# A change to a kernel

A Trainium2 kernel in Tile. Each change is traced through the code before it is run; then its result is given, and at the end why.

## The inputs

From the reference program:

~~~python
D_MODEL = 1024
BATCH = 1
SEQ = 512
DEPTH = 2
RW_HEADS = 8
RW_HEAD_DIM = 64
RW_WIDTH = RW_HEADS * RW_HEAD_DIM
RW_DECAY_LORA = 64
RW_ICLR_LORA = 64
RW_GATE_LORA = 128
RW_COLS = 3 * RW_WIDTH + RW_DECAY_LORA + RW_ICLR_LORA + RW_GATE_LORA
RW_GN_EPS = 64e-5
DA_HEADS = 4
DA_HEAD_DIM = 64
DA_WIDTH = DA_HEADS * 2 * DA_HEAD_DIM
DA_COLS = 3 * DA_WIDTH
DA_BLOCK = 128
GD_HEADS = 4
GD_HEAD_DIM = 128
GD_WIDTH = GD_HEADS * GD_HEAD_DIM
GD_CONV = 4
GD_CHUNK = 64
GD_COLS = 3 * GD_WIDTH + 2 * GD_HEADS + GD_WIDTH
N_BRANCH = 3
BRANCH_WIDTH = 512
GATE_COLS = N_BRANCH * D_MODEL
IN_COLS = RW_COLS + DA_COLS + GD_COLS + GATE_COLS
D_FF = 2816
ALPHA = (2.0 * DEPTH) ** 0.25
BETA = (8.0 * DEPTH) ** -0.25
kernel_name = "hybrid_rwkv7_diffattn_gdn_macaron_deepnorm"
F32 = jnp.float32
~~~

The reference program's inputs, by name, type and shape:

~~~text
x: float32 [1, 512, 1024]
ffn1_w_in: float32 [2, 1024, 5632]
ffn1_w_out: float32 [2, 2816, 1024]
ln1_g: float32 [2, 1024]
ln1_b: float32 [2, 1024]
mix_w_in: float32 [2, 1024, 8456]
rw_shift_mu: float32 [2, 1792]
rw_w0: float32 [2, 512]
rw_w_up: float32 [2, 64, 512]
rw_a0: float32 [2, 512]
rw_a_up: float32 [2, 64, 512]
rw_g_up: float32 [2, 128, 512]
rw_k_k: float32 [2, 512]
rw_k_a: float32 [2, 512]
rw_r_k: float32 [2, 8, 64]
rw_ln_g: float32 [2, 512]
rw_ln_b: float32 [2, 512]
da_lam_q1: float32 [2, 64]
da_lam_k1: float32 [2, 64]
da_lam_q2: float32 [2, 64]
da_lam_k2: float32 [2, 64]
da_norm_g: float32 [2, 128]
gd_conv_w: float32 [2, 4, 1536]
gd_a_log: float32 [2, 4]
gd_dt_bias: float32 [2, 4]
gd_norm_g: float32 [2, 128]
mix_w_branch: float32 [2, 3, 512, 1024]
mix_w_out: float32 [2, 1024, 1024]
ln2_g: float32 [2, 1024]
ln2_b: float32 [2, 1024]
ffn2_w_in: float32 [2, 1024, 5632]
ffn2_w_out: float32 [2, 2816, 1024]
ln3_g: float32 [2, 1024]
ln3_b: float32 [2, 1024]
~~~

## The kernel

This version passes the check below. Parts that the changes do not touch are left out, as marked.

~~~python
import math
from collections import deque
from contextlib import ExitStack
import concourse.bass as bass
import concourse.tile as tile
from concourse import mybir
from concourse._compat import with_exitstack
F32 = mybir.dt.float32
F32R = mybir.dt.float32r
I32 = mybir.dt.int32
ACTF = mybir.ActivationFunctionType
ALU = mybir.AluOpType
AX = mybir.AxisListType
D = 1024
T = 512
NT = T // 128
KD = D // 128
DEPTH = 2
DFF = 2816
NF = DFF // 128
RWW = 512
RW_COLS = 1792
# ... lines 23 to 25 left out
ALPHA = (2.0 * DEPTH) ** 0.25
LN_EPS = 1e-5
GN_EPS = 64e-5
GROUPS = [(0, 6), (6, 12), (12, 18), (18, 22)]
EARLY = 3
ORDER = []
for _c in "RDRDRRDGGDGG":
    _n = "RDG".index(_c)
    ORDER.append((_n, sum(n == _n for n, _ in ORDER)))
UNIT_COLS = [lambda h: [128 * c for c in (h, 4 + h, 8 + h)],
             lambda h: [DA0 + 128 * c for c in (h, 4 + h, 8 + h)],
             lambda h: [GD0 + 128 * c for c in (4 + h, h, 8 + h)] + [GD0 + 1544 + 128 * h]]
EWF = 3
AB = 1
AHEAD = 2
LOADED = 1
BLK = 8 * (16 * 128 + 16)
WIDTH = 4
CAP = 1300.0
PJB = 3
T2B = 50
WRB = 4
WPB = 3
class Queue:
    def __init__(self, eng, cost, est):
        self.eng, self.cost, self.est, self.t = eng, cost, est, 0.0
        self.last, self.inorder = None, False
    def __getattr__(self, op):
        f = getattr(self.eng, op)
        def call(*args, **kw):
            r = f(*args, **kw)
            self.est.log(self, op, args, kw)
            self.order(r.ins)
            return r
        return call
    def order(self, ins):
        if self.inorder and self.last is not None:
            self.est.tc.add_manual_dep(ins, self.last.name, mybir.DependencyInfo(
                mybir.DependencyClass.NoSync, mybir.DependencyReason.DATA), reason="order")
        self.last = ins
class Estimate:
    WAIT = 120.0
    def __init__(self, tc):
        nc = tc.nc
        self.tc = tc
        q = lambda eng, cost: Queue(eng, cost, self)
        self.nc, self.ready, self.stage = nc, {}, 0.0
        self.tensor = q(nc.tensor, self.c_pe)
        self.vector = q(nc.vector, lambda op, n, k: 70 + n * (0.52 if op in ("tensor_scalar", "tensor_copy") else 1.04))
        self.scalar = q(nc.scalar, self.c_act)
        self.gpsimd = q(nc.gpsimd, lambda op, n, k: 600 + 150 * n if k.get("op") == ALU.pow else 150 + 2.1 * n)
        self.sync = q(nc.sync, None)
        self.pe = self.tensor
        self.queues = (self.tensor, self.vector, self.scalar, self.gpsimd)
    @staticmethod
    def free(ap):
        n = 1
        for d in ap.shape[1:]:
            n *= d
        return n
    def c_pe(self, op, n, k):
        m = k["out"].shape[0]
        if op == "transpose":
            return 107
        if k["rhs"].dtype == F32R:
            return n / 2.4 / (1 if m > 32 else 4)
        return max(107, n / 0.6) / (1 if m > 64 else 1.7 if m > 32 else 2.7)
    def c_act(self, op, n, k):
        return 80 + n / 1.2 + (94 if any(hasattr(k.get(x), "tensor") for x in ("scale", "bias")) else 0)
# ... lines 95 to 111 left out
class Net:
    def __init__(self, ctx, tc, a):
# ... lines 114 to 117 left out
        pool = lambda name, bufs, **k: ctx.enter_context(tc.tile_pool(name=name, bufs=bufs, **k))
# ... lines 119 to 123 left out
        self.smp = pool("sm", 2)
        self.prm = pool("prm", 1)
        self.ps = pool("ps", 8 - PJB, space=bass.MemoryType.PSUM)
        self.consts()
    def t2(self, shape=(128, 512), dt=F32, name="t2"):
        return self.t2p.tile(list(shape), dt, tag="t2", name=name)
    def psum(self, shape=(128, 512), name="ps"):
        return self.ps.tile(list(shape), F32, tag="ps", name=name)
    def sm(self, n, name, bufs=None):
        return self.smp.tile([128, n], F32, tag=name, name=name, bufs=bufs)
    def m128(self, name):
        return self.smp.tile([128, 128], F32, tag="m", name=name, bufs=12)
    def mm(self, out, lhsT, rhs, **kw):
        return self.nc.tensor.matmul(out, lhsT, rhs, **kw)
    def tr(self, out, in_, ident):
        return self.nc.tensor.transpose(out, in_, ident)
    def consts(self):
        nc, c = self.nc, self.const
        P = 128
        self.ones = c.tile([P, P], F32, name="ones")
        nc.gpsimd.memset(self.ones, 1.0)
        self.ident = c.tile([P, P], F32, name="ident")
        nc.gpsimd.affine_select(out=self.ident, in_=self.ones, pattern=[[-1, P]], compare_op=ALU.is_equal,
                                fill=0.0, base=0, channel_multiplier=1)
        self.eps_t = {}
        self.wlast = None
    def more_consts(self):
        nc, c = self.nc, self.const
        P = 128
        def tri(name, sign, base):
            m = c.tile([P, P], F32, name=name)
            nc.gpsimd.affine_select(out=m, in_=self.ones, pattern=[[-sign, P]], compare_op=ALU.is_ge,
                                    fill=0.0, base=base, channel_multiplier=sign)
            return m
        self.m_gt = tri("m_gt", 1, -1)
        self.m_le = tri("m_le", -1, 0)
        self.r_gt, self.r_le = (c.tile([P, P], F32R, name=n) for n in ("r_gt", "r_le"))
        nc.gpsimd.tensor_copy(out=self.r_gt, in_=self.m_gt)
        nc.gpsimd.tensor_copy(out=self.r_le, in_=self.m_le)
        self.r_id = c.tile([P, P], F32R, name="r_id")
        nc.gpsimd.tensor_copy(out=self.r_id, in_=self.ident)
        self.neg = c.tile([P, 2, 2, P], F32R, name="neg")
# ... lines 166 to 169 left out
        def pair(name, src, r0):
            m = c.tile([P, P], F32, name=name)
            nc.gpsimd.tensor_copy(out=m, in_=src)
            nc.gpsimd.memset(m[r0:r0 + 64, 64 - r0:128 - r0], 0.0)
            return m
        self.b_gt = pair("b_gt", self.m_gt, 64)
        self.m3 = c.tile([P, 3, 64], F32, name="m3")
# ... lines 177 to 181 left out
        self.bd = c.tile([P, P], F32, name="bd")
# ... lines 183 to 185 left out
        b, nb = 16, P // 32
        self.lev = c.tile([P, P], F32, name="lev")
# ... lines 188 to 197 left out
        for _ in range(3):
# ... lines 199 to 203 left out
        self.ndist = c.tile([P, 512], F32, name="ndist")
# ... lines 205 to 208 left out
        self.mhalf = c.tile([P, 16], F32, name="mhalf")
        nc.gpsimd.memset(self.mhalf, -0.5)
    def bc(self, m, n):
        return m[:, None, :].to_broadcast([128, n, m.shape[-1]])
# ... lines 213 to 225 left out
    def w(self):
        self.ahead(AHEAD + 1)
        return self.ready.popleft()
    def ahead(self, n, split=True):
        while self.plan and len(self.ready) + len(self.raw) < n + LOADED:
            self.raw.append(self.load(*self.plan.popleft()))
        while split and self.raw and len(self.ready) < n:
            self.ready.append(self.parts(*self.raw.popleft()))
    def load(self, src, nk):
        raw = self.wrp.tile([128, 1024], F32, tag="wr", name="wr")[:, 0:nk * src.shape[1]]
        self.nc.sync.dma_start(out=raw.rearrange("p (k c) -> p k c", k=nk), in_=src.rearrange("(k p) c -> p k c", p=128))
        return raw, nk
    def parts(self, raw, nk, early=False):
        nc = self.nc
        n = raw.shape[-1]
        if n == 32 * KD:
            raw = raw.rearrange("p (k c) -> p k c", k=nk)[:, :, 0:8]
            w = self.wp.tile([128, 1024], F32R, tag="wh", name="wab")[:, 0:16 * KD].rearrange("p (k c) -> p k c", k=nk)
# ... lines 244 to 248 left out
        else:
            hi, lo = ([self.wp.tile([128, 1024], F32R, tag=t, name=t)[:, 0:n]] for t in ("wh", "wl"))
# ... lines 251 to 256 left out
    def plan_col(self, wd, c0):
        (self.plan if self.nearly >= EARLY else self.first).append((wd[:, c0:c0 + 128], 8))
        self.nearly += 1
    def plan_out(self, wd, k0, n):
        for half in range(2):
            for kp in range(0, n, 2):
                self.plan.append((wd[(k0 + kp) * 128:(k0 + kp + 2) * 128, 512 * half:512 * half + 512], 2))
    def plan_ffn(self, w_in, w_out):
        self.nearly = 0
        for g0, g1 in GROUPS:
            for j in range(g0, g1):
                self.plan_col(w_in, 128 * j)
                self.plan_col(w_in, DFF + 128 * j)
            self.plan_out(w_out, g0, g1 - g0)
# ... lines 271 to 286 left out
    def mm3(self, out, lh, rh, first, last):
        nc = self.nc
        self.mm(out, lh[0], rh[0], start=first, stop=False)
        self.mm(out, lh[0], rh[1], start=False, stop=False)
        self.mm(out, lh[1], rh[0], start=False, stop=last)
    def split(self, src, name):
        nc = self.nc
        hi = self.t2(dt=F32R, name=name + "h")
        lo = self.t2(dt=F32R, name=name + "l")
        nc.scalar.copy(out=hi, in_=src)
        nc.vector.tensor_tensor(out=lo, in0=src, in1=hi.bitcast(F32), op=ALU.subtract)
        return hi, lo
    HALF = (slice(0, 64), slice(64, 128))
    def halves(self, src, out, scale=1.0):
        nc = self.nc
        for h in range(2):
            a, b = self.HALF[h], self.HALF[1 - h]
            nc.scalar.activation(out=out[h][a], in_=src[a], func=ACTF.Copy, scale=scale)
            nc.vector.scalar_tensor_tensor(out=out[h][b], in0=src[a], scalar=scale, in1=out[h][a].bitcast(F32),
                                           op0=ALU.mult, op1=ALU.subtract)
        return out
    def twice(self, src, name):
        nc = self.nc
        hi = [self.t2(dt=F32R, name=name) for _ in range(2)]
        lo = self.t2(dt=F32R, name=name)
        for h in range(2):
            a, b = self.HALF[h], self.HALF[1 - h]
            nc.scalar.copy(out=hi[h][a], in_=src[a])
            nc.scalar.copy(out=hi[h][b], in_=src[a])
            nc.vector.tensor_tensor(out=lo[a], in0=src[a], in1=hi[h][a].bitcast(F32), op=ALU.subtract)
        return hi, lo
    def mm64(self, out, l, r, h, cl, cr):
        a = self.HALF[h]
        self.mm(out, l[h][:, cl], r[0][h][:, cr], start=True, stop=False)
        self.mm(out, l[h][a, cl], r[1][a, cr], start=False, stop=True)
    def load_lnp(self, g, b):
        t = []
        for s in (g, b):
            for j in range(2):
                r = self.t2(name="lnp")
                self.nc.sync.dma_start(out=r, in_=s[None, 512 * j:512 * j + 512].to_broadcast([128, 512]))
                t.append(r)
        return t
# ... lines 330 to 336 left out
        rs = self.sm(2, "lnrs")
# ... lines 338 to 352 left out
    def new_xT(self):
        self.xTh = self.xp.tile([128, KD, T], F32R, tag="xTh", name="xTh")
        self.xTl = self.xp.tile([128, KD, T], F32R, tag="xTl", name="xTl")
    def transpose_x(self, tt, xt):
        nc = self.nc
        for j in range(2):
            p = self.psum(name="xtp")
            for k in range(4):
                self.tr(p[:, 128 * k:128 * k + 128], xt[j][:, 128 * k:128 * k + 128], self.ident)
            pv = p.rearrange("p (k t) -> p k t", k=4)
            hi = self.xTh[:, 4 * j:4 * j + 4, 128 * tt:128 * tt + 128]
            lo = self.xTl[:, 4 * j:4 * j + 4, 128 * tt:128 * tt + 128]
            nc.scalar.copy(out=hi, in_=pv)
            nc.vector.tensor_tensor(out=lo, in0=pv, in1=hi.bitcast(F32), op=ALU.subtract)
    def proj(self, name="pj"):
        if self.early:
            return self.early.popleft()
        wc = self.w()
        p = self.ps.tile([128, 512], F32, tag="pj", name=name, bufs=PJB)
        for k in range(KD):
            self.mm3(p, (wc[0][k], wc[1][k]), (self.xTh[:, k, :], self.xTl[:, k, :]), k == 0, k == KD - 1)
            if k % 2:
                yield
        return p
    def early_w(self):
        self.ew = [self.parts(*self.load(*self.first.popleft()), early=True) for _ in range(min(EARLY, len(self.first)))]
    def early_proj(self, half):
        s = slice(256 * half, 256 * half + 256)
        for i, wc in enumerate(self.ew):
            if half == 0:
                self.early.append(self.ps.tile([128, 512], F32, tag="pj", name="pe", bufs=PJB))
            for k in range(KD):
                self.mm3(self.early[i][:, s], (wc[0][k], wc[1][k]), (self.xTh[:, k, s], self.xTl[:, k, s]),
                         k == 0, k == KD - 1)
            yield
    def early_all(self, ready):
        g = self.early_proj(0)
        for tt in (2, 3):
            next(g)
            self.transpose_x(tt, ready[tt])
        self.ahead(AHEAD)
        for h in (g, self.early_proj(1)):
            for _ in h:
                pass
        self.ew = []
    @staticmethod
    def last(gen):
        while True:
            try:
                next(gen)
            except StopIteration as e:
                return e.value
    def evict(self, ps, scale, acc, tt, half):
        nc = self.nc
        if acc[tt][half] is None:
            xs = self.t2(name="x")
            nc.sync.dma_start(out=xs, in_=self.res[128 * tt:128 * tt + 128, 512 * half:512 * half + 512])
            acc[tt][half] = xs
        xs = acc[tt][half]
        nc.vector.scalar_tensor_tensor(out=xs, in0=ps, scalar=scale, in1=xs, op0=ALU.mult, op1=ALU.add)
# ... lines 413 to 425 left out
    def last_w(self):
        self.ahead(2)
        w = [[self.ready.popleft() for _ in range(2)]]
        self.ahead(2, False)
        w.append([self.parts(*self.raw.popleft(), early=True) for _ in range(2)])
        return w
# ... lines 432 to 441 left out
        for tt in range(NT):
# ... lines 443 to 483 left out
        def load(tt):
            for j in range(2):
                self.nc.sync.dma_start(out=xt[tt][j], in_=x[128 * tt:128 * tt + 128, 512 * j:512 * j + 512])
# ... lines 487 to 492 left out
        for tt in (2, 3):
# ... lines 494 to 496 left out
        for _ in range(5):
            self.mm(p[:, 0:128], self.ident, self.ident, start=True, stop=True)
        for tt in range(2):
# ... lines 500 to 504 left out
    def params(self, l):
# ... lines 506 to 509 left out
        def put(name, ap):
            nonlocal r
            n = ap.shape[0]
            nc.sync.dma_start(out=rows[r:r + n, :], in_=ap)
            col[name] = r
            r += n
# ... lines 516 to 525 left out
        pt = self.prm.tile([128, 128], F32, tag="pt", name="pt")
        nc.vector.tensor_copy(out=pt, in_=p)
        P = {k: (lambda c0: (lambda j=0: pt[:, c0 + j:c0 + j + 1]))(c) for k, c in col.items()}
        dv = self.prm.tile([128, 32], F32, tag="dv", name="dv")
        dcol = {}
        n = 0
        def derive(name, src, cnt, s1, s2):
            nonlocal n
            c = col[src]
            nc.vector.tensor_scalar(out=dv[:, n:n + cnt], in0=pt[:, c:c + cnt], scalar1=s1, scalar2=s2,
                                    op0=ALU.mult, op1=ALU.add)
            P[name] = (lambda c0: (lambda j=0: dv[:, c0 + j:c0 + j + 1]))(n)
            n += cnt
# ... lines 539 to 552 left out
        self.lora = self.halves(lora, [self.prm.tile([128, RWW], F32R, tag=f"lora{e}", name="lora") for e in range(2)])
        self.gup = [self.prm.tile([128, RWW], F32R, tag=f"gup{e}", name="gup") for e in range(2)]
        nc.scalar.copy(out=self.gup[0], in_=gup)
# ... lines 556 to 560 left out
        ls = self.prm.tile([128, 3], F32, tag="ls", name="ls")
# ... lines 562 to 566 left out
        self.dtb = self.prm.tile([128, 4], F32, tag="dtb", name="dtb")
        self.nea = self.prm.tile([128, 4], F32, tag="nea", name="nea")
# ... lines 569 to 572 left out
    def inverse(self, Ls, whole):
        nc = self.nc
        n = len(Ls)
        r4 = lambda t: t.rearrange("p (n i) -> p n i", n=4)
# ... lines 577 to 582 left out
        B = self.t2((128, 2, 16, 16), name="LX")
# ... lines 584 to 593 left out
        for i in range(15):
            if i % 4 == 3:
                yield
            if i == 7:
                for L in Ls:
                    mLs.append(self.t2(name="imL"))
                    nc.gpsimd.tensor_tensor(out=r4(mLs[-1]), in0=r4(L), in1=self.bc(self.lev, 4), op=ALU.mult)
            m = 15 - i
            t = Tb[:, 0:m * (i + 1)].rearrange("p (a b) -> p a b", a=m)
            nc.vector.tensor_tensor(out=t, in0=Lb[:, i + 1:16, i:i + 1].to_broadcast([32 * n, m, i + 1]),
                                    in1=Xb[:, i:i + 1, 0:i + 1].to_broadcast([32 * n, m, i + 1]), op=ALU.mult)
            nc.vector.tensor_tensor(out=Xb[:, i + 1:16, 0:i + 1], in0=Xb[:, i + 1:16, 0:i + 1], in1=t, op=ALU.subtract)
        nc.sync.dma_start(out=diag(Xd), in_=Xb)
        yield
        X = [self.t2(name="iX") for _ in Ls]
        for e in range(n):
            nc.sync.dma_start(out=r4(X[e]), in_=full(Xd, e))
        yield
        Z = [self.t2(name="iZ") for _ in Ls]
        for e in range(n):
            nc.vector.transpose(out=Z[e], in_=X[e])
        for e in range(n):
            mL = mLs[e]
            p = self.psum(name="ip")
            for b in range(4):
                self.mm(blk(p, b), blk(mL, b), blk(Z[e], b), start=True, stop=True)
            nc.scalar.copy(out=mL, in_=p)
            yield
            pz = self.psum(name="ip")
# ... lines 623 to 625 left out
            nc.vector.transpose(out=X[e], in_=Z[e])
            yield
        for w, at in ((32, (0, 64)),) + (((64, (0,)),) if whole else ()):
            for e in range(n):
                L4, X4, Z4 = r4(Ls[e]), r4(X[e]), r4(Z[e])
                pt = self.t2((128, 4, w), name="ipt")
                ps = []
                for a in at:
                    p = self.psum((128, 4, w), name="ip")
                    for b in range(4):
                        self.mm(p[a:a + w, b, :], L4[a + w:a + 2 * w, b, a:a + w], Z4[a + w:a + 2 * w, b, a + w:a + 2 * w],
                                start=True, stop=True)
                    nc.scalar.copy(out=pt[a:a + w], in_=p[a:a + w])
                yield
                for a in at:
                    p = self.psum((128, 4, w), name="ip")
                    for b in range(4):
                        self.mm(p[a:a + w, b, :], X4[a:a + w, b, a:a + w], pt[a:a + w, b, :], start=True, stop=True)
                    nc.vector.tensor_scalar(out=Z4[a:a + w, :, a + w:a + 2 * w], in0=p[a:a + w], scalar1=-1.0,
                                            scalar2=None, op0=ALU.mult)
                if whole and w == 32:
                    p = self.psum((128, 4, w), name="ip")
                    for b in range(4):
                        self.mm(p[w:2 * w, b, :], pt[0:w, b, :], X4[0:w, b, 0:w], start=True, stop=True)
                    nc.scalar.activation(out=X4[w:2 * w, :, 0:w], in_=p[w:2 * w], func=ACTF.Copy, scale=-1.0)
                yield
        return Z
    def shift(self, p, j):
        nc = self.nc
        t = self.t2(name="sh")
        nc.scalar.activation(out=t, in_=p, func=ACTF.Identity, scale=self.P["omu"](j))
        nc.vector.scalar_tensor_tensor(out=t[:, 1:T], in0=p[:, 0:T - 1], scalar=self.P["mu"](j), in1=t[:, 1:T],
                                       op0=ALU.mult, op1=ALU.add)
        return t
    def rw_col(self, j):
        return self.shift((yield from self.proj()), j)
    def rw_lora(self):
        nc = self.nc
        t = yield from self.rw_col(12)
        nc.scalar.activation(out=t[0:64, :], in_=t[0:64, :], func=ACTF.Tanh)
        self.wdad = self.twice(t, "wdad")
        t = yield from self.rw_col(13)
        nc.scalar.activation(out=t, in_=t, func=ACTF.Tanh, scale=0.5)
        nc.vector.tensor_scalar(out=t, in0=t, scalar1=0.5, scalar2=0.5, op0=ALU.mult, op1=ALU.add)
        self.gd = self.split(t, "gd")
    def tok4(self, src, name):
        p = self.psum(name="tk")
        for tt in range(NT):
            self.tr(p[:, 128 * tt:128 * tt + 128], src[:, 128 * tt:128 * tt + 128], self.ident)
        t = self.t2((128, 4, 128), name=name)
        self.nc.scalar.copy(out=t.rearrange("p a b -> p (a b)"), in_=p)
        return t
    def rw_pair(self, j, r, k, v):
        nc, P, t2 = self.nc, self.P, self.t2
        TT = nc.vector.tensor_tensor
        STT = nc.vector.scalar_tensor_tensor
        cw = -math.exp(-0.5) / 2
        cs = slice(128 * j, 128 * j + 128)
        c8 = lambda t: t.rearrange("p (c i) -> p c i", c=8)
        hv = lambda t, h: t[:, 256 * h:256 * h + 256].rearrange("p (t i) -> p t i", t=2)
# ... lines 686 to 692 left out
        AR = quad("AR")
# ... lines 694 to 696 left out
        for tt in range(NT):
# ... lines 698 to 700 left out
        G = t2(name="G")
# ... lines 702 to 705 left out
        VU, KB = ([t2((128, 4, 128), name=n) for _ in range(2)] for n in ("VU", "KB"))
        p = self.psum((128, 4, 128), "pv2")
        for tt in range(NT):
# ... lines 709 to 717 left out
        E = lw
        nc.scalar.activation(out=E, in_=G, func=ACTF.Exp)
        nc.scalar.activation(out=G, in_=G, func=ACTF.Exp, scale=-1.0)
        Ef = self.sm(8, "Ef", bufs=4)
        nc.gpsimd.tensor_copy(out=Ef, in_=c8(E)[:, :, 63])
        n2 = self.sm(8, "n2", bufs=4)
        nn2 = self.sm(8, "nn2", bufs=4)
        nc.vector.tensor_reduce(out=n2, in_=c8(sq), axis=AX.X, op=ALU.add)
        nc.vector.tensor_scalar(out=n2, in0=n2, scalar1=1e-6, scalar2=None, op0=ALU.add)
        nc.vector.reciprocal(out=n2, in_=n2)
        nc.vector.tensor_scalar(out=nn2, in0=n2, scalar1=-1.0, scalar2=None, op0=ALU.mult)
        be = t2(name="be")
        for h in range(2):
            STT(out=hv(be, h), in0=hv(ta, h), scalar=1.0, in1=AR[h][:, :, 0, :], op0=ALU.add, op1=ALU.mult)
        STT(out=be, in0=be, scalar=0.5, in1=G, op0=ALU.mult, op1=ALU.mult)
        nc.scalar.activation(out=ta, in_=ta, func=ACTF.Identity, scale=P["hka"](j), bias=P["oka"](j))
        TT(out=k, in0=k, in1=ta, op=ALU.mult)
        STT(out=sq, in0=r, scalar=P["r_k"](j), in1=k, op0=ALU.mult, op1=ALU.mult)
        kap = k
        nc.gpsimd.tensor_tensor(out=kap, in0=k, in1=G, op=ALU.mult)
        for h in range(2):
            TT(out=c4(AR[h][:, :, 0, :])[:, :, :, 1:64], in0=c4(AR[h][:, :, 0, :])[:, :, :, 1:64],
               in1=c4(hv(E, h))[:, :, :, 0:63], op=ALU.mult)
            nc.gpsimd.tensor_tensor(out=AR[h][:, :, 1, :], in0=hv(r, h), in1=hv(E, h), op=ALU.mult)
        yield
        pb = self.psum(name="pb")
        self.mm(pb, self.bd, sq, start=True, stop=True)
        bv = v
        TT(out=bv, in0=v, in1=pb, op=ALU.mult)
        Z = []
        for e in range(2):
            rs = slice(64 * e, 64 * e + 64)
            p = self.psum((128, 4, 128), "pL")
            L = t2((128, 4, 128), name="L")
            for tt in range(NT):
                self.mm(p[:, tt, :], AR[tt // 2][rs, tt % 2, 0, :], be[rs, 128 * tt:128 * tt + 128], start=True, stop=True)
                STT(out=L[:, tt, :], in0=p[:, tt, :], scalar=n2[:, 2 * tt + e:2 * tt + e + 1], in1=self.b_gt,
                    op0=ALU.mult, op1=ALU.mult)
            Z.append(L.rearrange("p a b -> p (a b)"))
            yield
        inv = self.inverse(Z, False)
        next(inv)
        yield
        p = self.psum((128, 4, 128), "pk")
        for tt in range(NT):
            self.tr(p[:, tt, :], kap[:, 128 * tt:128 * tt + 128], self.ident)
        for q in range(2):
            qs = slice(64 * q, 64 * q + 64)
            nc.scalar.copy(out=KB[q][qs], in_=p[qs])
        p = self.psum((128, 4, 128), "pb")
        self.mm(p[64:128, 0, :], be[:, 0:64], self.ident, start=True, stop=True)
        for tt in range(1, NT):
            self.tr(p[:, tt, :], be[:, 128 * tt - 64:128 * tt + 64], self.ident)
        nc.scalar.copy(out=KB[0][64:128], in_=p[64:128])
        nc.scalar.copy(out=KB[1][0:64, 0:3], in_=p[0:64, 1:4])
        Z = yield from inv
        S = None
        Y = t2((128, 4, 128), name="Y")
        for tt in range(NT):
            h, tp = tt // 2, tt % 2
            M = t2((128, 2, 3, 64), name="M")
            for e in range(2):
                rs = slice(64 * e, 64 * e + 64)
                pM = self.psum((128, 3, 64), "pM")
                for q in range(2):
                    c = slice(128 * tt + 64 * q, 128 * tt + 64 * q + 64)
                    qs = slice(64 * q, 64 * q + 64)
                    os = slice(64 - 64 * q, 128 - 64 * q)
                    self.mm(pM[qs, 0:2 + q:1 + q, :], kap[rs, c], AR[h][rs, tp, :, qs], start=True, stop=True)
                    self.mm(pM[os, 1 + q, :], be[rs, c], AR[h][rs, tp, 1, qs], start=True, stop=True)
                TT(out=M[:, e], in0=pM, in1=self.m3, op=ALU.mult)
            yield
            R = self.smp.tile([128, 2, 2, 64], F32, tag="R", name="R", bufs=3)
            nb = nn2[:, 2 * tt:2 * tt + 2][:, :, None].to_broadcast([128, 2, 64])
            p = self.psum((128, 2, 64), "pMV")
            for e in range(2):
                for q in range(2):
                    qs = slice(64 * q, 64 * q + 64)
                    self.mm(p[qs, e, :], M[qs, e, 0, :], VU[q][qs, tt, 64 * e:64 * e + 64], start=True, stop=True)
            TT(out=R[:, :, 0, :], in0=p, in1=nb, op=ALU.mult)
            p = self.psum((128, 2, 64), "paT")
            self.tr(p.rearrange("p e i -> p (e i)"), AR[h][:, tp, 0, :], self.ident)
            TT(out=R[:, :, 1, :], in0=p, in1=nb, op=ALU.mult)
            yield
            p = self.psum((128, 128), "pW")
            for e in range(2):
                self.mm(p[64 * e:64 * e + 64, :], R[:, e, 1, :], Z[e][:, 128 * tt:128 * tt + 128], start=True, stop=True)
            W = self.m128("W")
            nc.scalar.copy(out=W, in_=p)
            yield
            Ss = []
            for q in range(2):
                c = 2 * tt + q
                qs = slice(64 * q, 64 * q + 64)
                os = slice(64 - 64 * q, 128 - 64 * q)
                Ss.append(S)
                pU = self.psum((128, 128), "pU")
                for e in range(2):
                    self.mm(pU[os, 64 * e:64 * e + 64], Z[e][:, 64 * c:64 * c + 64], R[:, e, 0, :],
                            start=e == 0, stop=c == 0, skip_group_check=True)
                if c > 0:
                    self.mm(pU[os, :], W[:, qs], S, start=False, stop=True, skip_group_check=True)
                nc.scalar.copy(out=VU[q][os, tt, :], in_=pU[os, :])
                yield
                if c < 7:
                    pS = self.psum((128, 128), "pS")
                    self.mm(pS, KB[q][:, tt, :], VU[q][:, tt, :], start=True, stop=True)
                    Sn = self.smp.tile([128, 128], F32, tag="S", name="S", bufs=8)
                    src = pS
                    if c > 0:
                        src = Sn
                        TT(out=Sn, in0=pS, in1=S, op=ALU.add)
                    S = Sn
                    STT(out=S, in0=src, scalar=Ef[:, c:c + 1], in1=self.bd, op0=ALU.mult, op1=ALU.mult)
                if q == 0:
                    yield
            pY = self.psum((128, 128), "pY")
            for q in range(2):
                qs = slice(64 * q, 64 * q + 64)
                for e in range(2):
                    self.mm(pY[qs, 64 * e:64 * e + 64], M[:, e, 1 + q, :], VU[q][:, tt, 64 * e:64 * e + 64],
                            start=e == 0, stop=Ss[q] is None, skip_group_check=True)
                if Ss[q] is not None:
                    self.mm(pY[qs, :], AR[h][:, tp, 1, qs], Ss[q], start=False, stop=True, skip_group_check=True)
            nc.scalar.copy(out=Y[:, tt, :], in_=pY)
        yield
        st = self.sm(16, "gn")
        Yg = Y.rearrange("p t (e i) -> p (t e) i", e=2)
        b64 = lambda t: t[:, :, None].to_broadcast([128, 8, 64])
        nc.vector.tensor_reduce(out=st[:, 0:8], in_=Yg, axis=AX.X, op=ALU.add)
        nc.vector.tensor_scalar(out=st[:, 0:8], in0=st[:, 0:8], scalar1=1.0 / 64, scalar2=None, op0=ALU.mult)
        TT(out=Yg, in0=Yg, in1=b64(st[:, 0:8]), op=ALU.subtract)
        sq = t2((128, 8, 64), name="ysq")
        nc.scalar.activation(out=sq, in_=Yg, func=ACTF.Square)
# ... lines 852 to 854 left out
        yield
        TT(out=Yg, in0=Yg, in1=b64(st[:, 8:16]), op=ALU.mult)
        yield
        p = self.psum(name="pyT")
        for tt in range(NT):
            self.tr(p[:, 128 * tt:128 * tt + 128], Y[:, tt, :], self.ident)
        pg = self.psum(name="pgl")
        self.mm3(pg, [t[:, cs] for t in self.gup], self.gd, True, True)
        y = t2(name="y")
        nc.scalar.activation(out=y, in_=p, func=ACTF.Identity, scale=P["ln_g"](j), bias=P["ln_b"](j))
        TT(out=y, in0=y, in1=bv, op=ALU.add)
        TT(out=y, in0=y, in1=pg, op=ALU.mult)
        self.ys[0][j] = y
    def gdn_ab(self):
        nc = self.nc
        w = self.w()
        p = self.ps.tile([128, 512], F32, tag="pj", name="pab", bufs=PJB)
        for k in range(KD):
            self.mm(p[0:16, :], w[k], self.xTh[:, k, :], start=k == 0, stop=False)
            self.mm(p[0:16, :], w[k], self.xTl[:, k, :], start=False, stop=k == KD - 1)
            if k % 4 == 3:
                yield
        ab = self.t2((128, 512), name="ab")[0:16]
        nc.scalar.copy(out=ab, in_=p[0:16])
        self.active.append([3, self.gdn_scalars(ab), 0.0])
    def gdn_scalars(self, ab):
# ... lines 881 to 883 left out
        for tt in range(NT):
# ... lines 885 to 888 left out
        sm = lambda n: self.prm.tile([128, 4, 4], F32, tag=n, name=n)
        V = nc.vector
# ... lines 891 to 910 left out
        gh = self.prm.tile([128, 4, 4], F32R, tag="gh", name="gh")
# ... lines 912 to 920 left out
        self.eG = self.prm.tile([128, 3, 16], F32, tag="eG", name="eG")
        nc.scalar.activation(out=self.eG, in_=p3, func=ACTF.Exp)
    def gdn_conv(self, ct):
        nc, P, t2 = self.nc, self.P, self.t2
        STT = nc.vector.scalar_tensor_tensor
# ... lines 926 to 933 left out
        STT(out=t, in0=t, scalar=1.0, in1=c, op0=ALU.add, op1=ALU.mult)
        return t
    def gdn_z(self):
        p = yield from self.proj("pz")
        sz = self.t2(name="sz")
        self.nc.scalar.activation(out=sz, in_=p, func=ACTF.Tanh, scale=0.5)
        self.nc.vector.scalar_tensor_tensor(out=sz, in0=sz, scalar=1.0, in1=p, op0=ALU.add, op1=ALU.mult)
        return sz
    def gdn_head(self, h, k, q, v, sz):
        nc, P, t2 = self.nc, self.P, self.t2
        TT = nc.vector.tensor_tensor
        STT = nc.vector.scalar_tensor_tensor
        KQ = [k, q]
# ... lines 947 to 962 left out
        TT(out=bs, in0=nrm[:, 0:4], in1=self.beta[:, :, h], op=ALU.mult)
        TT(out=bn2, in0=bs, in1=nrm[:, 0:4], op=ALU.mult)
        TT(out=kws, in0=bn2, in1=eG[:, 0, :], op=ALU.mult)
# ... lines 966 to 968 left out
        L = t2((128, 4, 128), name="gL")
        iT = t2((128, 4, 128), name="giT")
        for tp in range(2):
# ... lines 972 to 997 left out
        Z, = yield from self.inverse([L.rearrange("p a b -> p (a b)")], True)
        S = None
        O = t2((128, 4, 128), name="gO")
        for tt in range(NT):
            s = slice(128 * tt, 128 * tt + 128)
            z = Z[:, s]
            rv = self.m128("rv")
            nc.vector.tensor_scalar(out=rv, in0=Vt[:, tt, :], scalar1=bs[:, tt:tt + 1], scalar2=0.5,
                                    op0=ALU.mult, op1=ALU.mult)
            if tt > 0:
                rk = self.m128("rk")
                nc.vector.tensor_scalar(out=rk, in0=Kt[:, tt, :], scalar1=kws[:, tt:tt + 1], scalar2=-1.0,
                                        op0=ALU.mult, op1=ALU.mult)
                yield
                pw = self.psum((128, 128), "pgw")
                self.mm(pw, rk, z, start=True, stop=True)
                nw = self.m128("nw")
                nc.scalar.copy(out=nw, in_=pw)
            yield
            pv = self.psum((128, 128), "pv")
            self.mm(pv, z, rv, start=True, stop=tt == 0)
            if tt > 0:
                self.mm(pv, nw, S, start=False, stop=True)
            vn = self.m128("vn")
            nc.vector.tensor_copy(out=vn, in_=pv)
            if tt < NT - 1:
                kd = self.m128("kd")
                nc.vector.tensor_scalar(out=kd, in0=Kt[:, tt, :], scalar1=eG[:, 1, tt:tt + 1], scalar2=None, op0=ALU.mult)
            yield
            Sp = S
            if tt < NT - 1:
                pS = self.psum((128, 128), "pgS")
                self.mm(pS, kd, vn, start=True, stop=True)
                Sn = self.smp.tile([128, 128], F32, tag="S", name="gS", bufs=8)
                if tt > 0:
                    STT(out=Sn, in0=S, scalar=eG[:, 2, tt:tt + 1], in1=pS, op0=ALU.mult, op1=ALU.add)
                else:
                    nc.vector.tensor_copy(out=Sn, in_=pS)
                S = Sn
            o = O[:, tt, :]
            po = self.psum((128, 2, 128), "po")
            self.mm(po[:, 0, :], iT[:, tt, :], vn, start=True, stop=True)
            if tt > 0:
                self.mm(po[:, 1, :], KQ[1][:, s], Sp, start=True, stop=True)
                nc.scalar.activation(out=o, in_=po[:, 1, :], func=ACTF.Identity, scale=eG[:, 0, tt:tt + 1])
                TT(out=o, in0=o, in1=po[:, 0, :], op=ALU.add)
            else:
                nc.scalar.copy(out=o, in_=po[:, 0, :])
            sq = self.m128("gosq")
            nc.scalar.activation(out=sq, in_=o, func=ACTF.Square, scale=nqs[:, tt:tt + 1], accum_out=ss[:, tt:tt + 1])
        self.rsqrt(ss, ss, 1.0 / 128, 1e-6, 4)
        TT(out=ss, in0=ss, in1=nqs, op=ALU.mult)
        p = yield from self.norm_T(O, ss)
        y = t2(name="y")
        STT(out=y, in0=p, scalar=P["hgng"](), in1=sz, op0=ALU.mult, op1=ALU.mult)
        self.ys[2][h] = y
    def norm_T(self, O, rs):
        nc = self.nc
        for tt in range(NT):
            nc.vector.tensor_scalar(out=O[:, tt, :], in0=O[:, tt, :], scalar1=rs[:, tt:tt + 1], scalar2=None, op0=ALU.mult)
        yield
        p = self.psum(name="pyT")
        for tt in range(NT):
            self.tr(p[:, 128 * tt:128 * tt + 128], O[:, tt, :], self.ident)
        return p
    def da_col(self, ct):
        p = yield from self.proj()
        if ct < 4:
            return self.halves(p, [self.t2(dt=F32R, name="dq") for _ in range(2)], 2.0 ** (2 * ct - 1))
        if ct < 8:
            return self.twice(p, "dk")
        t = self.t2(name="dv")
        self.nc.scalar.copy(out=t, in_=p)
        return t
    def da_head(self, h, q, k, v):
        nc, P, t2 = self.nc, self.P, self.t2
        STT = nc.vector.scalar_tensor_tensor
        v = self.tok4(v, "dv")
        slope = 2.0 ** (-2 * (h + 1))
        O = t2((128, 4, 128), name="dO")
        rs = self.sm(4, "drs")
# ... lines 1079 to 1119 left out
    def merge(self, n, merged):
        nc = self.nc
        ys = self.prep(n)
        for dt in range(KD):
# ... lines 1124 to 1134 left out
            pb = self.ps.tile([128, 512], F32, tag="pj", name="pbr", bufs=PJB)
# ... lines 1136 to 1149 left out
    def prep(self, n):
        if n not in self.yps:
            self.finish(n)
            self.yps[n] = [self.split(self.ys[n][i], "ys") for i in range(4)]
        return self.yps[n]
    def main(self, merged):
        yield from self.rw_lora()
        for i, (n, h) in enumerate(ORDER):
            if i == AB:
                yield from self.gdn_ab()
            yield from self.unit(n, h)
        for n in range(3):
            yield from self.merge(n, merged)
# ... lines 1163 to 1177 left out
    def finish(self, n):
        while any(it[0] == n for it in self.active):
            self.pump(True)
    def pump(self, force=False):
        it = next((it for it in self.active if it[2] <= self.est.pe.t), None)
        if it is None:
# ... lines 1184 to 1193 left out
    def interleave(self, main):
        for _ in main:
            t = self.est.pe.t + CAP
            while self.est.pe.t < t and self.pump():
                pass
    def mix(self, l):
        self.active, self.ys, self.yps, merged = [], [{}, {}, {}], {}, []
        self.interleave(self.main(merged))
        acc = [[None, None] for _ in range(NT)]
        self.out_acc(merged[0:4], 0.5 / ALPHA, acc)
        self.out_last(merged[4:8], 0.5 / ALPHA, acc, self.a["ln2_g"][l], self.a["ln2_b"][l])
# ... lines 1205 to 1218 left out
_INS = ["x", "ffn1_w_in", "ffn1_w_out", "ln1_g", "ln1_b", "mix_w_in", "rw_shift_mu", "rw_w0", "rw_w_up", "rw_a0",
# ... lines 1220 to 1222 left out
def kernel(**inputs):
# ... lines 1224 to 1228 left out
    for name in _INS:
        v = _np.ascontiguousarray(inputs[name])
        arrays[f"in_{name}_dram"] = v
        aps[name] = nc.dram_tensor(f"in_{name}_dram", v.shape, mybir.dt.from_np(v.dtype), kind="ExternalInput").ap()
    out = nc.dram_tensor("out_0_dram", (1, T, D), F32, kind="ExternalOutput").ap()
# ... lines 1234 to 1238 left out
~~~

## The check

Each version is built for the chip and then run in the instruction-level simulator with its race detector on. The run must end, and the outputs must be finite and agree with the reference within bounds. A version can fail by a data race, a semaphore race, a deadlock, NaN or inf, wrong values, a read of memory that it has not written, or a refusal by the build. The simulator fills memory that was never written with NaN and refuses most reads of bytes that still belong to an earlier tile. Tile gives a tile its slot at its first write; tiles of one tag take their slots in the order in which the code first writes them, while other ready work may be reordered; a deadlock over slots is found when the kernel is built.

## Change 1, to the kernel above

~~~diff
--- before.py
+++ after.py
@@ -43,7 +43,7 @@
 WIDTH = 4
 CAP = 1300.0
 PJB = 3
-T2B = 50
+T2B = 52
 WRB = 4
 WPB = 3
 class Queue:
@@ -626,17 +626,19 @@
             nc.vector.transpose(out=X[e], in_=Z[e])
             yield
         for w, at in ((32, (0, 64)),) + (((64, (0,)),) if whole else ()):
+            pts = []
             for e in range(n):
-                L4, X4, Z4 = r4(Ls[e]), r4(X[e]), r4(Z[e])
-                pt = self.t2((128, 4, w), name="ipt")
-                ps = []
+                L4, Z4 = r4(Ls[e]), r4(Z[e])
+                pts.append(self.t2((128, 4, w), name="ipt"))
                 for a in at:
                     p = self.psum((128, 4, w), name="ip")
                     for b in range(4):
                         self.mm(p[a:a + w, b, :], L4[a + w:a + 2 * w, b, a:a + w], Z4[a + w:a + 2 * w, b, a + w:a + 2 * w],
                                 start=True, stop=True)
-                    nc.scalar.copy(out=pt[a:a + w], in_=p[a:a + w])
-                yield
+                    nc.scalar.copy(out=pts[e][a:a + w], in_=p[a:a + w])
+            yield
+            for e in range(n):
+                X4, Z4, pt = r4(X[e]), r4(Z[e]), pts[e]
                 for a in at:
                     p = self.psum((128, 4, w), name="ip")
                     for b in range(4):
@@ -648,7 +650,7 @@
                     for b in range(4):
                         self.mm(p[w:2 * w, b, :], pt[0:w, b, :], X4[0:w, b, 0:w], start=True, stop=True)
                     nc.scalar.activation(out=X4[w:2 * w, :, 0:w], in_=p[w:2 * w], func=ACTF.Copy, scale=-1.0)
-                yield
+            yield
         return Z
     def shift(self, p, j):
         nc = self.nc
@@ -744,18 +746,18 @@
         self.mm(pb, self.bd, sq, start=True, stop=True)
         bv = v
         TT(out=bv, in0=v, in1=pb, op=ALU.mult)
-        Z = []
+        Ls = [t2((128, 4, 128), name="L") for _ in range(2)]
+        ps = [self.psum((128, 4, 128), "pL") for _ in range(2)]
+        for tt in range(NT):
+            for e in range(2):
+                rs = slice(64 * e, 64 * e + 64)
+                self.mm(ps[e][:, tt, :], AR[tt // 2][rs, tt % 2, 0, :], be[rs, 128 * tt:128 * tt + 128], start=True, stop=True)
         for e in range(2):
-            rs = slice(64 * e, 64 * e + 64)
-            p = self.psum((128, 4, 128), "pL")
-            L = t2((128, 4, 128), name="L")
             for tt in range(NT):
-                self.mm(p[:, tt, :], AR[tt // 2][rs, tt % 2, 0, :], be[rs, 128 * tt:128 * tt + 128], start=True, stop=True)
-                STT(out=L[:, tt, :], in0=p[:, tt, :], scalar=n2[:, 2 * tt + e:2 * tt + e + 1], in1=self.b_gt,
+                STT(out=Ls[e][:, tt, :], in0=ps[e][:, tt, :], scalar=n2[:, 2 * tt + e:2 * tt + e + 1], in1=self.b_gt,
                     op0=ALU.mult, op1=ALU.mult)
-            Z.append(L.rearrange("p a b -> p (a b)"))
-            yield
-        inv = self.inverse(Z, False)
+        yield
+        inv = self.inverse([L.rearrange("p a b -> p (a b)") for L in Ls], False)
         next(inv)
         yield
         p = self.psum((128, 4, 128), "pk")
@@ -765,81 +767,97 @@
             qs = slice(64 * q, 64 * q + 64)
             nc.scalar.copy(out=KB[q][qs], in_=p[qs])
         p = self.psum((128, 4, 128), "pb")
-        self.mm(p[64:128, 0, :], be[:, 0:64], self.ident, start=True, stop=True)
         for tt in range(1, NT):
             self.tr(p[:, tt, :], be[:, 128 * tt - 64:128 * tt + 64], self.ident)
+        self.mm(p[64:128, 0, :], be[:, 0:64], self.ident, start=True, stop=True)
         nc.scalar.copy(out=KB[0][64:128], in_=p[64:128])
         nc.scalar.copy(out=KB[1][0:64, 0:3], in_=p[0:64, 1:4])
         Z = yield from inv
-        S = None
-        Y = t2((128, 4, 128), name="Y")
-        for tt in range(NT):
-            h, tp = tt // 2, tt % 2
-            M = t2((128, 2, 3, 64), name="M")
-            for e in range(2):
-                rs = slice(64 * e, 64 * e + 64)
-                pM = self.psum((128, 3, 64), "pM")
+        Ms = [[], []]
+        for h in range(2):
+            ps = [self.psum((128, 2, 3, 64), "pM") for _ in range(2)]
+            for tp in range(2):
                 for q in range(2):
-                    c = slice(128 * tt + 64 * q, 128 * tt + 64 * q + 64)
+                    c = slice(256 * h + 128 * tp + 64 * q, 256 * h + 128 * tp + 64 * q + 64)
                     qs = slice(64 * q, 64 * q + 64)
                     os = slice(64 - 64 * q, 128 - 64 * q)
-                    self.mm(pM[qs, 0:2 + q:1 + q, :], kap[rs, c], AR[h][rs, tp, :, qs], start=True, stop=True)
-                    self.mm(pM[os, 1 + q, :], be[rs, c], AR[h][rs, tp, 1, qs], start=True, stop=True)
-                TT(out=M[:, e], in0=pM, in1=self.m3, op=ALU.mult)
-            yield
-            R = self.smp.tile([128, 2, 2, 64], F32, tag="R", name="R", bufs=3)
-            nb = nn2[:, 2 * tt:2 * tt + 2][:, :, None].to_broadcast([128, 2, 64])
-            p = self.psum((128, 2, 64), "pMV")
+                    for e in range(2):
+                        rs = slice(64 * e, 64 * e + 64)
+                        self.mm(ps[e][qs, tp, 0:2 + q:1 + q, :], kap[rs, c], AR[h][rs, tp, :, qs], start=True, stop=True)
+                        self.mm(ps[e][os, tp, 1 + q, :], be[rs, c], AR[h][rs, tp, 1, qs], start=True, stop=True)
+            for e in range(2):
+                M = t2((128, 2, 3, 64), name="M")
+                TT(out=M, in0=ps[e], in1=self.m3[:, None, :, :].to_broadcast([128, 2, 3, 64]), op=ALU.mult)
+                Ms[e].append(M)
+            yield
+        nb = nn2[:, :, None].to_broadcast([128, 8, 64])
+        R = [t2((128, 4, 2, 64), name="R") for _ in range(2)]
+        R8 = [t.rearrange("p t e i -> p (t e) i") for t in R]
+        p = self.psum((128, 4, 2, 64), "pMV")
+        for tt in range(NT):
             for e in range(2):
                 for q in range(2):
                     qs = slice(64 * q, 64 * q + 64)
-                    self.mm(p[qs, e, :], M[qs, e, 0, :], VU[q][qs, tt, 64 * e:64 * e + 64], start=True, stop=True)
-            TT(out=R[:, :, 0, :], in0=p, in1=nb, op=ALU.mult)
-            p = self.psum((128, 2, 64), "paT")
-            self.tr(p.rearrange("p e i -> p (e i)"), AR[h][:, tp, 0, :], self.ident)
-            TT(out=R[:, :, 1, :], in0=p, in1=nb, op=ALU.mult)
-            yield
-            p = self.psum((128, 128), "pW")
+                    self.mm(p[qs, tt, e, :], Ms[e][tt // 2][qs, tt % 2, 0, :], VU[q][qs, tt, 64 * e:64 * e + 64], start=True, stop=True)
+        TT(out=R8[0], in0=p.rearrange("p t e i -> p (t e) i"), in1=nb, op=ALU.mult)
+        yield
+        p = self.psum((128, 4, 128), "paT")
+        for tt in range(NT):
+            self.tr(p[:, tt, :], AR[tt // 2][:, tt % 2, 0, :], self.ident)
+        TT(out=R8[1], in0=p.rearrange("p t (e i) -> p (t e) i", e=2), in1=nb, op=ALU.mult)
+        W, U0 = t2((128, 4, 128), name="W"), t2((128, 4, 128), name="U0")
+        p = self.psum((128, 4, 128), "pW")
+        for tt in range(NT):
             for e in range(2):
-                self.mm(p[64 * e:64 * e + 64, :], R[:, e, 1, :], Z[e][:, 128 * tt:128 * tt + 128], start=True, stop=True)
-            W = self.m128("W")
-            nc.scalar.copy(out=W, in_=p)
-            yield
-            Ss = []
-            for q in range(2):
-                c = 2 * tt + q
-                qs = slice(64 * q, 64 * q + 64)
-                os = slice(64 - 64 * q, 128 - 64 * q)
-                Ss.append(S)
+                self.mm(p[64 * e:64 * e + 64, tt, :], R[1][:, tt, e, :], Z[e][:, 128 * tt:128 * tt + 128], start=True, stop=True)
+        for q in range(2):
+            nc.scalar.copy(out=W[:, :, 64 - 64 * q:128 - 64 * q], in_=p[:, :, 64 * q:64 * q + 64])
+        p = self.psum((128, 4, 128), "pU0")
+        for tt in range(NT):
+            for e in range(2):
+                for q in range(2):
+                    c = 2 * tt + q
+                    self.mm(p[64 - 64 * q:128 - 64 * q, tt, 64 * e:64 * e + 64], Z[e][:, 64 * c:64 * c + 64], R[0][:, tt, e, :],
+                            start=True, stop=True)
+        nc.scalar.copy(out=U0, in_=p)
+        yield
+        Sh = [t2((128, 4, 128), name="S") for _ in range(2)]
+        Ss = [None]
+        for c in range(8):
+            tt, q = c // 2, c % 2
+            os = slice(64 - 64 * q, 128 - 64 * q)
+            S = Ss[c]
+            if c > 0:
                 pU = self.psum((128, 128), "pU")
-                for e in range(2):
-                    self.mm(pU[os, 64 * e:64 * e + 64], Z[e][:, 64 * c:64 * c + 64], R[:, e, 0, :],
-                            start=e == 0, stop=c == 0, skip_group_check=True)
+                self.mm(pU, W[:, tt, :], S, start=True, stop=True)
+                TT(out=VU[q][os, tt, :], in0=pU[os, :], in1=U0[os, tt, :], op=ALU.add)
+            else:
+                nc.scalar.copy(out=VU[q][os, tt, :], in_=U0[os, tt, :])
+            yield
+            if c < 7:
+                pS = self.psum((128, 128), "pS")
+                self.mm(pS, KB[q][:, tt, :], VU[q][:, tt, :], start=True, stop=True)
+                Sn = Sh[c // 4][:, c % 4, :]
+                src = pS
                 if c > 0:
-                    self.mm(pU[os, :], W[:, qs], S, start=False, stop=True, skip_group_check=True)
-                nc.scalar.copy(out=VU[q][os, tt, :], in_=pU[os, :])
+                    src = Sn
+                    TT(out=Sn, in0=pS, in1=S, op=ALU.add)
+                STT(out=Sn, in0=src, scalar=Ef[:, c:c + 1], in1=self.bd, op0=ALU.mult, op1=ALU.mult)
+                Ss.append(Sn)
                 yield
-                if c < 7:
-                    pS = self.psum((128, 128), "pS")
-                    self.mm(pS, KB[q][:, tt, :], VU[q][:, tt, :], start=True, stop=True)
-                    Sn = self.smp.tile([128, 128], F32, tag="S", name="S", bufs=8)
-                    src = pS
-                    if c > 0:
-                        src = Sn
-                        TT(out=Sn, in0=pS, in1=S, op=ALU.add)
-                    S = Sn
-                    STT(out=S, in0=src, scalar=Ef[:, c:c + 1], in1=self.bd, op0=ALU.mult, op1=ALU.mult)
-                if q == 0:
-                    yield
-            pY = self.psum((128, 128), "pY")
+        Y = t2((128, 4, 128), name="Y")
+        pY = self.psum((128, 4, 128), "pY")
+        for tt in range(NT):
+            h, tp = tt // 2, tt % 2
             for q in range(2):
                 qs = slice(64 * q, 64 * q + 64)
+                S = Ss[2 * tt + q]
                 for e in range(2):
-                    self.mm(pY[qs, 64 * e:64 * e + 64], M[:, e, 1 + q, :], VU[q][:, tt, 64 * e:64 * e + 64],
-                            start=e == 0, stop=Ss[q] is None, skip_group_check=True)
-                if Ss[q] is not None:
-                    self.mm(pY[qs, :], AR[h][:, tp, 1, qs], Ss[q], start=False, stop=True, skip_group_check=True)
-            nc.scalar.copy(out=Y[:, tt, :], in_=pY)
+                    self.mm(pY[qs, tt, 64 * e:64 * e + 64], Ms[e][h][:, tp, 1 + q, :], VU[q][:, tt, 64 * e:64 * e + 64],
+                            start=e == 0, stop=S is None, skip_group_check=True)
+                if S is not None:
+                    self.mm(pY[qs, tt, :], AR[h][:, tp, 1, qs], S, start=False, stop=True, skip_group_check=True)
+        nc.scalar.copy(out=Y, in_=pY)
         yield
         st = self.sm(16, "gn")
         Yg = Y.rearrange("p t (e i) -> p (t e) i", e=2)
@@ -1028,7 +1046,7 @@
             if tt < NT - 1:
                 pS = self.psum((128, 128), "pgS")
                 self.mm(pS, kd, vn, start=True, stop=True)
-                Sn = self.smp.tile([128, 128], F32, tag="S", name="gS", bufs=8)
+                Sn = self.smp.tile([128, 128], F32, tag="S", name="gS", bufs=4)
                 if tt > 0:
                     STT(out=Sn, in0=S, scalar=eG[:, 2, tt:tt + 1], in1=pS, op0=ALU.mult, op1=ALU.add)
                 else:
~~~

### Trace

1. The hunks in order.
- `T2B` 50 to 52: two more slots of tag "t2".
- `inverse`: each level splits into two loops over `e`; both `pt` tiles are live together; yields move outside the loops.
- `rw_pair` L part: two "pL" PSUM tiles written alternately, with `Ls` allocated up front.
- "pb": the matmul into `p[64:128, 0, :]` moves after the three transposes.
- `M`, `R`, `W`, `U0`, `Sh`, `Y` become t2 tiles batched over `tt`. PSUM tiles pM, pMV, paT, pW, pU0 and pY grow to whole or near-whole banks. `W` is stored with column halves swapped. The U sum is split into `U0` plus `pU`.
- `gdn_head`: tag "S" `bufs` 8 to 4.

2. `inverse`. Does the split read a value too early? The first loop reads `L4` and `Z4[a+w:a+2w, b, a+w:a+2w]` and writes `pts[e]`. The second loop writes `Z4[a:a+w, :, a+w:a+2w]` and `X4`, each of its own `e`. The `e` chains share no tile, so the values are unchanged. Every `p` is copied out before the next yield. Each `a` keeps its own PSUM tile.

3. pL. `ps[0]` takes lhsT from rows 0:64 and `ps[1]` from rows 64:128. Each row tile therefore has its own bank, as the Trainium skill, "PSUM — Partial Sum Buffer", requires: different row tiles may not write one bank at once. Shape (128,4,128) fp32 is 2048 B. Every matmul has `start=True, stop=True` on its own columns; a start clears bits, not data. The scalar index `2*tt+e` runs 0 to 7, as before. Both readers are traced before the yield.

4. pb. All four writes have K=128 and use disjoint blocks. The matmul's start leaves the data of blocks 1 to 3 in place. `KB[0][64:128]` reads blocks 0 to 3 and `KB[1][0:64, 0:3]` reads blocks 1 to 3; all of these are written.

5. pM. The shape (128,2,3,64) is 384 fp32, 1536 B. Is every element written before the full read?
- q=0: `[0:64, tp, 0:2:1]` gives slots 0 and 1; `[64:128, tp, 1]`.
- q=1: `[64:128, tp, 0:3:2]` gives slots 0 and 2; `[0:64, tp, 2]`.
All three slots are covered on both halves. For h=1, tp=1, q=1, `c` is 448:512, equal to the old tt=3. `ps[e]` sees only row range `rs` of its own `e`. `m3` broadcast over `tp` gives a 4-dim operand with one PSUM input, which is legal on VectorE. `Ms[e][h]` is filled in h order, so `Ms[e][tt//2][qs, tt%2, 0, :]` is the old `M[qs, e, 0, :]`.

6. pMV. This tile is 512 fp32, one bank, with 16 matmuls alternating q. Do two row tiles collide? q=0 uses rows 0:64 and writes partitions 0:64 (quadrants 0 and 1). q=1 uses rows 64:128 and writes quadrants 2 and 3. The same PSUM page measures the TensorE collision on one bank × quadrant, and states that different quadrants of a bank may be accessed together. Here row tile and quadrant go together, so each quadrant sees one row tile only. The page also quotes a vendor rule worded by bank alone, so some doubt remains. `VU[q][qs]` holds V; its writers are partly in lines left out of `rw_pair`. `nb` index `(t e)` = 2t+e matches the old `nn2[:, 2*tt:2*tt+2]`.

7. paT and pW. paT has four K=128 transposes, regrouped `(t e) i` into `R8[1]`, which equals the old `R[:, e, 1, :]` per tt. pW writes `p[64e:64e+64, tt, :]` for both e and all tt, so it is fully written. The copies give `W[:, :, 64:128] = p[:, :, 0:64]` (q=0) and `W[:, :, 0:64] = p[:, :, 64:128]` (q=1). Both halves are written.

8. Does the swap match its use? `pU = W[:, tt, :].T @ S`, so output row j comes from W column j. For c=2 (tt=1, q=0), `os` = 64:128; those columns hold old `W[:, 0:64]` = old `W[:, qs]`. For c=1 (q=1), `os` = 0:64, which holds old `W[:, 64:128]`. Both match. The other 64 rows of `pU` are finite and unread.

9. pU0. The outputs `p[os, tt, 64e:64e+64]` over tt, e and q cover 128 partitions × 512 columns. All have K=128, each with its own start. lhsT `Z[e][:, 64c:64c+64]` and rhs `R[0][:, tt, e, :]` equal the old operands. `nc.scalar.copy(out=U0, in_=p)` reads only written bytes.

10. The recurrence.
- c=0: `Ss[0]` is None, so ScalarE copies `U0[64:128, 0]` into `VU[0][64:128, 0]`. `Sn = Sh[0][:, 0]` is written from `pS`.
- c=1: `S = Sh[0][:, 0]`. The TT has one PSUM input and one SBUF input, and both start at `os`. `Sn = Sh[0][:, 1]`.
- c=4: S is `Sh[0][:, 3]` and Sn is `Sh[1][:, 0]`.
- c=6: Sn is `Sh[1][:, 2]`, appended as `Ss[7]`.
- c=7: reads `Ss[7]`, and no pS follows.
`Sh[1][:, 3]` is never written and never read. `Ss[c]` is the state before chunk c, as in the old code. The U writes touch `VU[q][os]` and leave the V rows `qs` alone. `name="S"` in `t2` keeps tag "t2".

11. pY. One bank now holds 8 groups. Does a later start destroy an open sum? For tt=0, q=0: e=0 starts, clearing the bits of quadrants 0 and 1, and writes columns 0:64. e=1 finds clear bits at 64:128 and overwrites. For q=1 the same happens on quadrants 2 and 3, and then the S matmul adds onto set bits. For tt=1, the start clears the bits of tt=0's finished sums and keeps their data. Columns 192:256 are clear for e=1, and the S matmul adds. The Trainium skill, "TensorE: Matmul & The Clock Gate", states that matmuls start and end in program order. Writes into one tile carry Tile's dependencies, so each group closes before the next start. For tt=3, q=1 the index is `Ss[7]`. The old code also passed `stop=True` on both e for c=0.

12. Tag "S" in gdn. `rw_pair` no longer uses the smp tag "S", so the single printed user sets `bufs=4`. A head writes Sn at tt=0, 1, 2. Each Sn is released after the next trip's `po[:, 1, :]` matmul and, where that trip has one, its `STT`. The Sn write and the last read of `Sp` are traced with no yield between them. A head therefore holds one slot at a yield and two in passing. Four heads in lockstep would hold 4 and need a fifth. ORDER ends "GGDGG" behind projection work, which staggers them; `pump` and `unit` are left out.

13. Space and t2 pressure. t2 grows by 4096 B. Tag "S" frees 4×512 = 2048 B, and tag "R" goes, freeing 3×1024 = 3072 B. The net is −1024 B per partition. A pair now holds 4 M, 2 R, W, U0 and 2 Sh at various times, against one or two M and Y before: roughly 6 more at peak, against 2 more slots. `kap` and `be` are released earlier. The number of units live together depends on `unit` and `pump`, which are left out, so the peak cannot be formed. PSUM tag "ps" has 5 slots. No new PSUM tile is held across a yield, and at most two are needed together.

14. Forecast. Indices, coverage and accumulation bits match the old computation, and space shrinks. The riskiest new access is the eight groups in the pY bank, each opened by `start=e == 0` in program order. A slot deadlock on "t2" or "S" is possible but not shown by the printed lines. A pass is expected.

Verdict before the run: it passes the check (chance of passing: 72 in 100).

### Result

The version passed the check.

## Why change 1 passed

A near version failed with a data race:

~~~text
PsumBankConflict: PSUM bank conflict (core 0): PE WRITE(pM_3972) and the earlier PE WRITE(pM_3972) both use PSUM bank 4, partitions 0-31, and nothing orders them: the earlier instruction is PE instruction #2312 and engine PE is only synchronized with PE instructions through #2296. PSUM collision: two Tensor Engine matmuls from different row tiles (stationary operands at SBUF partitions 0 and 64, tiling mode 64x64) write the same PSUM bank quadrant (partitions 0-63 and 0-63) without ordering. The PE array runs different row tiles of one tiling mode concurrently; on trn2 this is NRT error 1004 (PSUM_COLLISION) at 4 or more fp32 columns per matmul and silently wrong sums at 1-2 columns.
[cut]
~~~

From that version to this one (the hunks that bear on the fault; 2 others are left out):

~~~diff
--- before.py
+++ after.py
@@ -774,22 +774,21 @@
         nc.scalar.copy(out=KB[1][0:64, 0:3], in_=p[0:64, 1:4])
         Z = yield from inv
-        Ms = []
-        for tt in range(NT):
-            h, tp = tt // 2, tt % 2
-            p = self.psum((128, 2, 3, 64), "pM")
-            for e in range(2):
-                rs = slice(64 * e, 64 * e + 64)
+        Ms = [[], []]
+        for h in range(2):
+            ps = [self.psum((128, 2, 3, 64), "pM") for _ in range(2)]
+            for tp in range(2):
                 for q in range(2):
-                    c = slice(128 * tt + 64 * q, 128 * tt + 64 * q + 64)
+                    c = slice(256 * h + 128 * tp + 64 * q, 256 * h + 128 * tp + 64 * q + 64)
                     qs = slice(64 * q, 64 * q + 64)
                     os = slice(64 - 64 * q, 128 - 64 * q)
-                    self.mm(p[qs, e, 0:2 + q:1 + q, :], kap[rs, c], AR[h][rs, tp, :, qs], start=True, stop=True)
-                    self.mm(p[os, e, 1 + q, :], be[rs, c], AR[h][rs, tp, 1, qs], start=True, stop=True)
-            M = t2((128, 2, 3, 64), name="M")
-            TT(out=M, in0=p, in1=self.m3[:, None, :, :].to_broadcast([128, 2, 3, 64]), op=ALU.mult)
-            Ms.append(M)
-            if tt == 1:
-                yield
-        yield
+                    for e in range(2):
+                        rs = slice(64 * e, 64 * e + 64)
+                        self.mm(ps[e][qs, tp, 0:2 + q:1 + q, :], kap[rs, c], AR[h][rs, tp, :, qs], start=True, stop=True)
+                        self.mm(ps[e][os, tp, 1 + q, :], be[rs, c], AR[h][rs, tp, 1, qs], start=True, stop=True)
+            for e in range(2):
+                M = t2((128, 2, 3, 64), name="M")
+                TT(out=M, in0=ps[e], in1=self.m3[:, None, :, :].to_broadcast([128, 2, 3, 64]), op=ALU.mult)
+                Ms[e].append(M)
+            yield
         nb = nn2[:, :, None].to_broadcast([128, 8, 64])
         R = [t2((128, 4, 2, 64), name="R") for _ in range(2)]
~~~

The weakest place was the batched pM tile. Its matmuls take `kap[rs, c]` and `be[rs, c]` with `rs = slice(64 * e, 64 * e + 64)`, so e=0 and e=1 are different row tiles, at SBUF partitions 0 and 64. The output partitions `qs` and `os` depend on q alone, so both row tiles write partitions 0:64.

The near version put both into one tile, `p[qs, e, ...]` and `p[os, e, ...]`, 1536 B in one bank. The message states the rule: matmuls from different row tiles of one tiling mode run concurrently and may not write one bank quadrant unordered. The pair is likely e=0, q=1 into `p[os, e, 1 + q, :]` and e=1, q=0 into `p[qs, e, 0:2 + q:1 + q, :]`, both on partitions 0:64.

The line that holds is `ps = [self.psum((128, 2, 3, 64), "pM") for _ in range(2)]` with writes to `ps[e]`: the bank is shared over `tp`, not over `e`. The kernel before the change was protected by allocating `pM` inside the `e` loop.

The message and the measurement in the Trainium skill, "PSUM — Partial Sum Buffer", speak of bank × quadrant; the vendor rule quoted there forbids the whole bank. pMV puts two row tiles on different quadrants of one bank; on the chip this is not run.

The trace in hindsight. Step 5 decided it: "`ps[e]` sees only row range `rs` of its own `e`"; step 3 applied the same rule to pL. Step 14 ranked pY as riskiest instead of pM.

Step 11 is too broad in "Writes into one tile carry Tile's dependencies": the message shows two PE writes into `pM_3972` that nothing orders. pY holds because all its matmuls have K=128, a single row tile, in program order.

The result settles the slot doubts on "S" and "t2" (steps 12, 13) and, for the simulator only, pMV (step 6). Steps 6, 12 and 13 rested on left-out lines; "roughly 6 more" was an estimate that leaves out `Z`, whose last read moved from the last `pU` to the pU0 matmuls. Step 1 is false in saying that `M` and `Y` become t2 tiles: the kernel before the change already made both with `t2`.

To carry over. When matmuls with K=64 operands are batched into a larger PSUM tile, list each matmul's operand start partition against its output bank and quadrants. Two different start partitions of one tiling mode on the same bank and quadrant need separate PSUM tiles, or a wait or an explicit drain between them.
